# A change to a kernel

A Trainium2 kernel in raw Bass. Each change is traced through the code before it is run; then its result is given, and at the end why.

## The inputs

From the reference program:

~~~python
D_MODEL = 1024
BATCH = 1
SEQ = 512
DEPTH = 2
N_META = 16
EXPAND = 2
D_INNER = EXPAND * D_MODEL
N_A = DEPTH // 2
N_B = DEPTH - N_A
GLA_HEADS = 4
GLA_DK_TOTAL = D_INNER // 2
GLA_HEAD_K = GLA_DK_TOTAL // GLA_HEADS
GLA_HEAD_V = D_INNER // GLA_HEADS
GLA_GATE_RANK = 16
GLA_GATE_NORMALIZER = 16.0
GLA_CHUNK = 16
GLA_IN_COLS = 2 * GLA_DK_TOTAL + D_INNER + GLA_GATE_RANK + D_INNER
FOX_HEADS = 16
FOX_HEAD_DIM = D_INNER // FOX_HEADS
FOX_BLOCK = 128
FOX_IN_COLS = 2 * D_INNER
KV_COLS = 2 * D_INNER + FOX_HEADS
RMS_EPS = 1e-6
NEG_INF = -1e30
kernel_name = "gla_fox_yoco_meta_hybrid"
_drawn_inputs = setup_inputs
def setup_inputs(seed: int = 0) -> dict:
    key = jax.random.key(seed)
    ks = jax.random.split(key, 16)
    f32 = jnp.float32
    nrm = lambda k, shape, scale: jax.random.normal(k, shape, f32) * scale
    return {
        "x": nrm(ks[0], (BATCH, SEQ, D_MODEL), 1.0),
        "meta_tokens": nrm(ks[1], (N_META, D_MODEL), 1.0),
        "norm_g": 1.0 + nrm(ks[2], (DEPTH, D_MODEL), 0.02),
        "gla_w_in": nrm(ks[3], (N_A, D_MODEL, GLA_IN_COLS), D_MODEL ** -0.5),
        "gla_w_gate_up": nrm(ks[4], (N_A, GLA_GATE_RANK, GLA_DK_TOTAL), GLA_GATE_RANK ** -0.5),
        "gla_b_gate": nrm(ks[5], (N_A, GLA_DK_TOTAL), 0.02),
        "gla_head_norm_g": 1.0 + nrm(ks[6], (N_A, GLA_HEAD_V), 0.02),
        "gla_w_out": nrm(ks[7], (N_A, D_INNER, D_MODEL), 0.5 * D_INNER ** -0.5),
        "kv_norm_g": 1.0 + nrm(ks[8], (D_MODEL,), 0.02),
        "fox_w_kv": nrm(ks[9], (D_MODEL, KV_COLS), D_MODEL ** -0.5),
        "fox_b_forget": nrm(ks[10], (FOX_HEADS,), 0.02),
        "fox_w_in": nrm(ks[11], (N_B, D_MODEL, FOX_IN_COLS), D_MODEL ** -0.5),
        "fox_w_out": nrm(ks[12], (N_B, D_INNER, D_MODEL), 0.5 * D_INNER ** -0.5),
        "final_norm_g": 1.0 + nrm(ks[13], (D_MODEL,), 0.02),
    }
def setup_inputs(seed=0):
    import zlib
    import numpy as np
    out = dict(_drawn_inputs(seed))
    spreads = {}
    factors = {'norm_g': 4.274,
     'gla_b_gate': 8.0,
     'gla_head_norm_g': 8.0,
     'kv_norm_g': 8.0,
     'fox_b_forget': 8.0,
     'final_norm_g': 2.746}
    for name, (base, spread) in spreads.items():
        noise = np.random.default_rng([zlib.crc32(name.encode()), seed]).standard_normal(out[name].shape)
        drawn = base * np.exp(spread * noise) if base else spread * noise
        out[name] = __import__('jax').numpy.asarray(drawn.astype(out[name].dtype))
    for name, factor in factors.items():
        out[name] = (out[name] * factor).astype(out[name].dtype)
    return out
~~~

## The kernel

This version passes the check below. Parts that the changes do not touch are left out, as marked.

~~~python
import concourse.bass as bass
from concourse import mybir
from contextlib import ExitStack
F32 = mybir.dt.float32
F32R = mybir.dt.float32r
I32 = mybir.dt.int32
ALU = mybir.AluOpType
ACT = mybir.ActivationFunctionType
AX = mybir.AxisListType
P = 128
D_MODEL = 1024
D_INNER = 2 * D_MODEL
META = 16
SEQ = 512
T = META + SEQ
HALF = T // 2
KT = D_MODEL // P
BLK = 128
NBLK = SEQ // BLK
BANK = 512
# ... lines 21 to 26 left out
RANK = 16
# ... lines 28 to 30 left out
EPS = 1e-6
LO_RING, HI_RING = 6, 4
AHEAD = 3
C_IDENT, C_BELOW, C_NEG, C_RESET = 0, 128, 256, 384
C_HEAD = C_RESET + T
C_ONES = C_HEAD + FOX_HEADS
C_ALL = C_ONES + P
G_NORM0, G_KV, G_NORM1, G_FIN, B_GATE, G_HEAD, B_F, V_ALL = 0, 8, 16, 24, 32, 40, 44, 45
# ... lines 39 to 60 left out
HS = SEQ // 2
WARM = 12
R_HI, R_MID, R_LO, R_ALL = 0, 32, 64, 64 + META
ROOT_AT, CUM_AT = 272, 432
def gla_strips(h):
    return [f"Q{h}0", f"Q{h}1", f"K{h}0", f"K{h}1", f"V{h}0", f"R{h}0", f"V{h}1", f"R{h}1", f"V{h}2", f"R{h}2", f"V{h}3", f"R{h}3"]
def gla_jobs(h):
    first = ["Q00", "Q01", "K00", "G00", "G01"] if h == 0 else [f"Q{h}0", f"G{h}1", f"Q{h}1", f"K{h}0"]
    return (first + [f"K{h}1", f"V{h}0", f"R{h}0", f"X{h}0", f"V{h}1", f"R{h}1", f"V{h}2", f"A{h}0", f"X{h}1", f"R{h}2",
                     f"A{h}1", f"X{h}2", f"V{h}3", f"A{h}2", f"X{h}3", f"R{h}3", f"A{h}3"] + ([f"G{h + 1}0"] if h + 1 < GLA_HEADS else []))
# ... lines 71 to 74 left out
JOBS = (["LOW"] + [j for h in range(GLA_HEADS) for j in gla_jobs(h)] + [f"W{d}" for d in range(KT)]
        + ["k0", "LOWF", "q0", "v0", "x0", "v1"] + [j for h in range(FOX_HEADS) for j in fox_step(h)] + [f"w{d}" for d in range(KT)])
JOB = {j: n for n, j in enumerate(JOBS)}
# ... lines 78 to 88 stand in the diff
        _slots += 1
    _same = [j for j in PLACE if PLACE[j] == PLACE[_job]]
    BEFORE[_job] = _same[-2] if len(_same) > 1 else None
# ... lines 92 to 96 left out
def span(j):
    return BLK * j, min(BLK, T - BLK * j)
def two(ap):
    return ap.rearrange("p (h n) -> p h n", h=2)
def program(nc, xT, consts, vecs, w_low, w_up, w_all, w_f, out):
    with ExitStack() as c:
        def sb(name, shape, dt=F32, on=c):
            return on.enter_context(nc.sbuf_tensor(name, shape, dt))
        def sem(name):
            return c.enter_context(nc.semaphore(name))
# ... lines 107 to 113 stand in the diff
            raw = sb("raw", [P, LO_RING, CH], F32, one)
        y_lo = sb("y_lo", [P, YT, T], F32R)
        w_lo = sb("w_lo", [P, LO_RING, CH], F32R)
        w_hi = sb("w_hi", [P, HI_RING, CH], F32R)
        with ExitStack() as one:
            sq = sb("sq", [P, 2, T], F32, one)
        sum_parts = sb("sum_parts", [P, 2, T], F32R)
        ones_r = sb("ones_r", [P, P], F32R)
        acc = sb("acc", [P, T])
        rstd = sb("rstd", [P, T])
        rtok = sb("rtok", [P, NBLK + 1])
        f_raw = sb("f_raw", [P, KT, RANK])
        f_w = sb("f_w", [P, KT, RANK])
        zeros = sb("zeros", [P, P])
        with ExitStack() as one:
# ... lines 129 to 143 left out
            qm = sb("qm", [P, CT, META], F32, one)
            km = sb("km", [P, CT, META], F32, one)
# ... lines 146 to 149 left out
            gsr = sb("gsr", [P, 2, T], F32, one)
            with ExitStack() as two_:
                g_hi = sb("g_hi", [P, A_ALL], F32R, two_)
# ... lines 153 to 159 stand in the diff
                zl = sb("zl", [P, KT, T], F32R, two_)
            with ExitStack() as two_:
                z_hi = sb("z_hi", [P, YT, SEQ], F32R, two_)
                sb("z_rest", [P, YT * META], F32, two_)
                with ExitStack() as three:
                    y_hi = sb("y_hi", [P, YT, T], F32R, three)
                with ExitStack() as three:
# ... lines 167 to 178 left out
                    tot = sb("tot", [P, NBLK], F32, three)
                    inv = sb("inv", [P, NBLK], F32, three)
                    sb("f_rest", [P, 2 * KT * T - 2 * SEQ - 2 * T - 2 * (NBLK + 1) * P - SUB_ALL - NBLK * FOX_HEADS - 2 * AF_ALL - PR_W[1] - 3 * NBLK], F32, three)
# ... lines 182 to 188 stand in the diff
        fb, f_a, f_t, f_u = (y[0:FOX_HEADS, i, :] for i in (15, 14, 13, 12))
# ... lines 190 to 195 stand in the diff
        ident = cst[:, C_IDENT:C_IDENT + P]
        below = cst[:, C_BELOW:C_BELOW + P].bitcast(I32)
        above = cst[:, C_NEG:C_NEG + P]
        reset = cst[:, C_RESET:C_RESET + T]
        ones = cst[:, C_ONES:C_ONES + P]
        def bank(b, c0=0, c1=BANK, p0=0, p1=P):
            return psum[p0:p1, b * BANK + c0:b * BANK + c1]
        def halves(b, rows=P):
            return psum[0:rows, b * BANK:(b + 2) * BANK].rearrange("p (h n) -> p h n", h=2)[:, :, 0:HALF]
        def slot(job):
            return PLACE[job]
# ... lines 207 to 209 left out
        x_loaded = [sem(f"x_loaded{k}") for k in range(KT)]
        w_loaded = [sem(f"w_loaded{n}") for n in range(LO_RING)]
        ones_loaded = sem("ones_loaded")
        first_loaded, first_hi, first_lo = (sem(n) for n in ("first_loaded", "first_hi", "first_lo"))
        vec_loaded, low_loaded, cst_loaded, up_loaded, f_loaded, stored = (
            sem(n) for n in ("vec_loaded", "low_loaded", "cst_loaded", "up_loaded", "f_loaded", "stored"))
        hi_made, lo_made = sem("hi_made"), sem("lo_made")
        job_done, half_done, sums_done, score_done, rtok_done, prob_done = (
# ... lines 218 to 225 stand in the diff
            sem(n) for n in ("g_read", "g_abs", "g_exp", "g_ln", "g_min", "g_log", "g_cum", "dif_made", "exp_made", "mul_made"))
        masked, ghi_made, glo_made, hsq_made, hacc_made, y_made, yn_made, yhi_made, ylo_made = (
            sem(n) for n in ("masked", "ghi_made", "glo_made", "hsq_made", "hacc_made", "y_made", "yn_made", "yhi_made", "ylo_made"))
# ... lines 229 to 234 stand in the diff
            sem(n) for n in ("f_copied", "f_sum", "f_logit", "f_abs", "f_exp", "f_ln", "f_min", "f_log", "f_cum", "cum_done",
                             "cum_made", "sums_kept", "sub_made", "pads"))
        sub_loaded = [sem(f"sub_loaded{b}") for b in range(NBLK)]
        kf_made, khi_made, klo_made, qf_made, qhi_made, qlo_made, biased = (
            sem(n) for n in ("kf_made", "khi_made", "klo_made", "qf_made", "qhi_made", "qlo_made", "biased"))
        fvt_made, fvhi_made, fvlo_made, fr_made, fsilu_made = (
            sem(n) for n in ("fvt_made", "fvhi_made", "fvlo_made", "fr_made", "fsilu_made"))
        max_made, prob_made, inv_made, prob_scaled, ahi_made, alo_made, fy_made, zhi_made, zlo_made = (
            sem(n) for n in ("max_made", "prob_made", "inv_made", "prob_scaled", "ahi_made", "alo_made", "fy_made", "zhi_made", "zlo_made"))
        o_made, osq_made, oacc_made, scaled, final_made, tail_done = (
            sem(n) for n in ("o_made", "osq_made", "oacc_made", "scaled", "final_made", "tail_done"))
        def wait_slot(pe, job):
            b = BEFORE[job]
            if b is None:
# ... lines 249 to 255 stand in the diff
                h, n = int(b[1]), int(b[2])
                if kind == "G":
                    pe.wait_ge(g_read, 2 * h + n + 1)
                elif kind == "Q":
                    pe.wait_ge(q_made, 2 * h + n + 1)
                elif kind == "K":
                    pe.wait_ge(k_made, 2 * h + n + 1)
                elif kind == "V":
# ... lines 264 to 288 left out
        def wait_chunk_used(eng, n):
            name = CHUNKS[n]
            if name[0] not in "Ww":
                eng.wait_ge(job_done, JOB[name] + 1)
            elif name[2] == "b":
                eng.wait_ge(job_done, JOB[name[0:2]] + 1)
            else:
                eng.wait_ge(half_done, int(name[1]) + 1 + (KT if name[0] == "w" else 0))
        def done(eng, job):
            eng.wait_ge(job_done, JOB[job] + 1)
        block = c.enter_context(nc.Block())
        @block.sync
        def _(sp):
# ... lines 302 to 305 left out
            for k in range(KT):
                sp.dma_start(hT[:, k, :], xT[:, k, :]).then_inc(x_loaded[k], 16)
# ... lines 308 to 312 left out
            sp.dma_start(ones, consts[:, C_ONES:C_ALL]).then_inc(ones_loaded, 16)
            load(2)
            sp.dma_start(cst[:, 0:C_ONES], consts[:, 0:C_ONES]).then_inc(cst_loaded, 16)
            load(3)
            sp.dma_start(f_raw[:], w_f).then_inc(f_loaded, 16)
            sp.wait_ge(up_hi, 1)
            sp.wait_ge(g_stack_zeroed, 1)
            for r in (R_HI, R_MID):
                sp.dma_start(up_stack[r:r + RANK, :].bitcast(F32), up_h.bitcast(F32)).then_inc(up_stacked, 16)
            sp.wait_ge(up_lo, 1)
            sp.dma_start(up_stack[R_LO:R_LO + RANK, :].bitcast(F32), up_l.bitcast(F32)).then_inc(up_stacked, 16)
            def spread_sums(h):
# ... lines 325 to 330 left out
                for b in range(NBLK):
                    n = KEYS[b]
                    sp.dma_start(sub[:, SUB_AT[b]:SUB_AT[b] + n], sums[h:h + 1, 0:n].to_broadcast([P, n])).then_inc(sub_loaded[b], 16)
# ... lines 334 to 339 left out
            for half in range(2):
                c0 = half * HS
                for d in range(0, KT, 2):
                    sp.wait_ge(final_made, (half * KT + d) // 2 + 1)
                    sp.dma_start(out[:, d:d + 2, c0:c0 + HS], hT[:, d:d + 2, META + c0:META + c0 + HS]).then_inc(stored, 16)
            sp.wait_ge(stored, 16 * KT)
        @block.gpsimd
        def _(pool):
            nc.gpsimd.memset(y_lo[0:R_ALL, 12:15, :].bitcast(F32), 0.0).then_inc(g_stack_zeroed, 1)
            pool.wait_ge(cst_loaded, 16)
            for h in range(FOX_HEADS):
                for b in range(NBLK):
                    pool.wait_ge(sub_loaded[b], 16 * (h + 1))
                    diag = sub[:, SUB_AT[b] + KEYS[b] - BLK:SUB_AT[b] + KEYS[b]]
                    nc.gpsimd.tensor_tensor(diag, diag, above, ALU.add).then_inc(sub_made, 1)
        @block.scalar
        def _(act):
            def split(n):
                if n >= len(CHUNKS):
                    return
                act.wait_ge(w_loaded[n % LO_RING], 16 * (n // LO_RING + 1))
                if n >= HI_RING:
                    wait_chunk_used(act, n - HI_RING)
                nc.scalar.activation(w_hi[:, n % HI_RING, :], raw[:, n % LO_RING, :], ACT.Copy).then_inc(hi_made, 1)
            def ahead(name):
                split(CHUNK[name] + AHEAD)
            def root(name, n_values):
                n = ROOTS.index(name)
# ... lines 368 to 382 stand in the diff
                nc.scalar.activation(xh[:, k, :], hT[:, k, :], ACT.Copy, scale=vec[:, G_NORM0 + k:G_NORM0 + k + 1]).then_inc(xh_made, 1)
                if k == 0:
                    act.wait_ge(first_loaded, 16)
                    nc.scalar.activation(w_hi[:, 0, 0:CH // 2], raw[:, 0, 0:CH // 2], ACT.Copy).then_inc(first_hi, 1)
                if k == 2:
                    act.wait_ge(w_loaded[0], 16)
                    nc.scalar.activation(w_hi[:, 0, CH // 2:CH], raw[:, 0, CH // 2:CH], ACT.Copy).then_inc(hi_made, 1)
# ... lines 390 to 406 stand in the diff
            def gate_abs(h, t):
                act.wait_ge(g_read, 2 * h + t + 1)
                if h:
                    act.wait_ge(mul_made, (h - 1) * len(MULS) + MULS.index("qj0") + 1)
                col = B_GATE + h * CT + t
                nc.scalar.activation(s1[:, t, :], s2[:, t, :], ACT.Abs, bias=vec[:, col:col + 1]).then_inc(g_abs, 1)
            def gate_log(h):
                act.wait_ge(g_abs, 2 * h + 2)
                nc.scalar.activation(s1[:], s1[:], ACT.Exp, scale=-1.0).then_inc(g_exp, 1)
                act.wait_ge(g_exp, h + 1)
                nc.scalar.activation(s1[:], s1[:], ACT.Ln, bias=1.0).then_inc(g_ln, 1)
            def dif(h, name):
                act.wait_ge(dif_made, h * len(DIFS) + DIFS.index(name) + 1)
            def gla_value(h, v):
# ... lines 421 to 423 left out
                nc.scalar.activation(two(gvt2[v % 2]), halves(slot(f"V{h}{v}")), ACT.Copy).then_inc(vt_made, 1)
            def decays(h):
# ... lines 426 to 428 left out
                nc.scalar.activation(qd[:], s1[:, :, 0:SEQ], ACT.Exp, scale=1 / GATE_NORM).then_inc(exp_made, 1)
                nc.scalar.activation(kd[:], s1[:, :, 0:SEQ], ACT.Exp, scale=-1 / GATE_NORM).then_inc(exp_made, 1)
# ... lines 431 to 433 left out
                nc.scalar.activation(q32[:, 1], v[:, 1, :, 1, :], ACT.Exp, scale=1 / GATE_NORM).then_inc(exp_made, 1)
                nc.scalar.activation(k32[:, 0], v[:, 0, :, 0, :], ACT.Exp, scale=-1 / GATE_NORM)
                nc.scalar.activation(k32[:, 1], v[:, 1, :, 0, :], ACT.Exp, scale=-1 / GATE_NORM).then_inc(exp_made, 1)
# ... lines 437 to 439 left out
                nc.scalar.activation(q64[:, 1], v[:, 1, :, 1, :], ACT.Exp, scale=1 / GATE_NORM).then_inc(exp_made, 1)
                nc.scalar.activation(k64[:, 0], v[:, 0, :, 0, :], ACT.Exp, scale=-1 / GATE_NORM)
                nc.scalar.activation(k64[:, 1], v[:, 1, :, 0, :], ACT.Exp, scale=-1 / GATE_NORM).then_inc(exp_made, 1)
                dif(h, "end")
                nc.scalar.activation(kb[:], s2[:, :, 0:SEQ], ACT.Exp, scale=-1 / GATE_NORM).then_inc(exp_made, 1)
                act.wait_ge(exp_made, h * len(EXPS) + EXPS.index("k64") + 1)
                nc.scalar.activation(s1[:, :, BLK:T], b_[:, :, BLK:T], ACT.Exp, scale=1 / GATE_NORM).then_inc(exp_made, 1)
                nc.scalar.activation(eb[:], b_[:, :, BLK - 1:SEQ:BLK], ACT.Exp, scale=1 / GATE_NORM).then_inc(exp_made, 1)
                nc.scalar.activation(qm[:], b_[:, :, SEQ:T], ACT.Exp, scale=1 / GATE_NORM).then_inc(exp_made, 1)
                nc.scalar.activation(km[:], b_[:, :, SEQ:T], ACT.Exp, scale=-1 / GATE_NORM).then_inc(exp_made, 1)
            def gla_values_hi(h, v):
# ... lines 451 to 453 left out
                act.wait_ge(rtok_made, 2)
                if n:
                    done(act, f"A{h}{v - 1}" if v else f"A{h - 1}3")
                if n == 0:
                    act.wait_ge(stack_zeroed, 1)
# ... lines 459 to 466 left out
            def gla_square(h, v):
# ... lines 468 to 470 left out
                elif h:
                    act.wait_ge(hacc_made, 3 * h)
                    act.wait_ge(rstd_made, h + 1)
                else:
                    act.wait_ge(rstd_made, 1)
                nc.scalar.activation(sq[:, v % 2, :], joined(slot(f"A{h}{v}")), ACT.Square).then_inc(hsq_made, 1)
            def gla_scores_hi(h):
# ... lines 478 to 480 left out
                nc.scalar.activation(g_hi[:, 0:400], bank(4, 0, 400), ACT.Copy).then_inc(ghi_made, 1)
                act.wait_ge(masked, 3 * h + 1)
                nc.scalar.activation(g_hi[:, 400:800], bank(5, 0, 400), ACT.Copy).then_inc(ghi_made, 1)
                act.wait_ge(masked, 3 * h + 2)
                nc.scalar.activation(g_hi[:, 800:1200], bank(6, 0, 400), ACT.Copy).then_inc(ghi_made, 1)
                act.wait_ge(masked, 3 * h + 3)
                nc.scalar.activation(g_hi[:, 1200:1344], bank(7, 0, 144), ACT.Copy).then_inc(ghi_made, 1)
                if h == 0:
                    act.wait_ge(stack_zeroed, 2)
                nc.scalar.activation(g_hi[R_LO:R_ALL, A_LAST:A_ALL], bank(7, 144, 160, 0, META), ACT.Copy)
                nc.scalar.activation(g_hi[R_HI:META, A_LAST:A_ALL], bank(7, 144, 160, 0, META), ACT.Copy).then_inc(ghi_made, 1)
            def head_sum_hi(h):
                act.wait_ge(hacc_made, 3 * h + 3)
                nc.scalar.activation(sum_parts[:, 0, :], acc[:], ACT.Copy).then_inc(sum_hi, 1)
            def y_high(h):
                act.wait_ge(yn_made, 2 * h + 2)
                act.wait_ge(score_done, GLA_HEADS)
                for i in range(4 * h, 4 * h + 4):
# ... lines 499 to 505 stand in the diff
                    gate_abs(0, 1)
                    ahead("K01")
# ... lines 508 to 550 left out
                if h == 0:
                    act.wait_ge(ones_loaded, 16)
                    nc.scalar.activation(ones_r[:], ones, ACT.Copy).then_inc(ones_made, 1)
# ... lines 554 to 638 left out
            nc.scalar.activation(f_t, f_t, ACT.Exp, scale=-1.0).then_inc(f_exp, 1)
            keys_hi(0)
            act.wait_ge(f_exp, 1)
            nc.scalar.activation(f_t, f_t, ACT.Ln, bias=1.0).then_inc(f_ln, 1)
# ... lines 643 to 682 left out
            for d in range(KT - 1):
# ... lines 684 to 688 left out
                nc.scalar.activation(sq[:, d % 2, 0:SEQ], hT[:, d, META:T], ACT.Square).then_inc(osq_made, 1)
                nc.scalar.activation(hT[:, d, META:T], hT[:, d, META:T], ACT.Copy, scale=vec[:, G_FIN + d:G_FIN + d + 1]).then_inc(scaled, 1)
# ... lines 691 to 696 left out
            for half in range(2):
                cols = slice(META + half * HS, META + half * HS + HS)
                act.wait_ge(o_made, KT + half)
# ... lines 700 to 706 stand in the diff
                if n >= len(CHUNKS):
                    return
                dve.wait_ge(hi_made, n + 1)
                nc.vector.tensor_tensor(w_lo[:, n % LO_RING, :], raw[:, n % LO_RING, :], w_hi[:, n % HI_RING, :].bitcast(F32),
                                        ALU.subtract).then_inc(lo_made, 1)
            def ahead(name):
                split(CHUNK[name] + AHEAD)
            def tt(out, a, b, op, made):
                nc.vector.tensor_tensor(out, a, b, op).then_inc(made, 1)
            def inverse(name, dst):
                n = ROOTS.index(name)
# ... lines 718 to 728 stand in the diff
                                               op0=ALU.mult, op1=ALU.subtract).then_inc(xl_made, 1)
                if k == 0:
                    dve.wait_ge(first_hi, 1)
                    tt(w_lo[:, 0, 0:CH // 2], raw[:, 0, 0:CH // 2], w_hi[:, 0, 0:CH // 2].bitcast(F32), ALU.subtract, first_lo)
                if k == 2:
                    dve.wait_ge(hi_made, 1)
                    tt(w_lo[:, 0, CH // 2:CH], raw[:, 0, CH // 2:CH], w_hi[:, 0, CH // 2:CH].bitcast(F32), ALU.subtract, lo_made)
# ... lines 736 to 741 stand in the diff
                    tt(acc[:], sq[:, 0, :], sq[:, 1, :], ALU.add, added)
                else:
# ... lines 744 to 752 stand in the diff
                if h:
                    dve.wait_ge(exp_made, h * len(EXPS))
                tt(two(s2[:, t, :]), halves(slot(f"G{h}{t}")), two(rstd[:]), ALU.mult, g_read)
            def gate_min(h, t):
                dve.wait_ge(g_abs, 2 * h + t + 1)
                col = B_GATE + h * CT + t
                nc.vector.tensor_scalar(s2[:, t, :], s2[:, t, :], vec[:, col:col + 1], 0.0, ALU.add, ALU.min).then_inc(g_min, 1)
            def gate_sums(h):
# ... lines 761 to 764 left out
                for t in range(CT):
                    nc.vector.tensor_tensor_scan(b_[:, t, :], reset, s2[:, t, :], 0.0, ALU.mult, ALU.add).then_inc(g_cum, 1)
# ... lines 767 to 786 left out
            def muls_q(h):
# ... lines 788 to 801 left out
                for j in (3, 2, 1, 0):
                    t0, w = span(j + 1)
# ... lines 804 to 846 left out
            def gla_mask(h):
                dve.wait_ge(score_done, h + 1)
                nc.vector.copy_predicated(bank(5, 0, BLK), below, zeros[:]).then_inc(masked, 1)
# ... lines 850 to 852 left out
                nc.vector.copy_predicated(bank(7, 144, 160, 0, META), below[0:META, 0:META], zeros[0:META, 0:META]).then_inc(masked, 1)
# ... lines 854 to 862 left out
            def gla_out(h, v):
# ... lines 864 to 866 left out
                nc.vector.scalar_tensor_tensor(y[:, n, :], joined(slot(f"A{h}{v}")), vec[:, G_HEAD + v:G_HEAD + v + 1], gsr[:, v % 2, :],
                                               op0=ALU.mult, op1=ALU.mult).then_inc(y_made, 1)
                if v == 1:
                    dve.wait_ge(sums_done, h + 1)
# ... lines 871 to 878 left out
            def head_norm(h):
                inverse(f"h{h}", acc[:])
                dve.wait_ge(rstd_made, h + 2)
                dve.wait_ge(y_made, 4 * h + 4)
                for i in (4 * h, 4 * h + 2):
                    tt(y[:, i:i + 2, :], y[:, i:i + 2, :], acc[:].rearrange("p (a n) -> p a n", a=1).to_broadcast([P, 2, T]), ALU.mult, yn_made)
            def y_low(h):
                for i in range(4 * h, 4 * h + 4):
                    dve.wait_ge(yhi_made, i + 1)
                    tt(y_lo[:, i, :], y[:, i, :], y_hi[:, i, :].bitcast(F32), ALU.subtract, ylo_made)
            for h in range(GLA_HEADS):
# ... lines 890 to 898 stand in the diff
                    ahead("Q01")
                    gate_min(0, 0)
                    gla_key(0, 0)
                    ahead("K00")
                    gate_min(0, 1)
                    nc.vector.memset(gv_hi[0:R_ALL, NBLK, :].bitcast(F32), 0.0).then_inc(stack_zeroed, 1)
                    nc.vector.memset(g_hi[0:R_ALL, A_LAST:A_ALL].bitcast(F32), 0.0).then_inc(stack_zeroed, 1)
                    dve.wait_ge(cst_loaded, 16)
# ... lines 907 to 919 left out
                if h:
                    ahead(f"Q{h}1")
                    ahead(f"K{h}0")
                decays(h)
                if h:
                    ahead(f"K{h}1")
                else:
                    gla_gate(0, 0)
# ... lines 928 to 937 stand in the diff
                gla_values_lo(h, 0)
                ahead(f"R{h}0")
                ahead(f"V{h}1")
# ... lines 941 to 971 left out
            for d in range(KT):
# ... lines 973 to 977 left out
                if d == 1:
                    dve.wait_ge(sums_done, 5)
# ... lines 980 to 985 left out
                nc.vector.scalar_tensor_tensor(zl[:, d, :], hT[:, d, :], vec[:, G_KV + d:G_KV + d + 1], zh[:, d, :].bitcast(F32),
                                               op0=ALU.mult, op1=ALU.subtract).then_inc(zl_made, 1)
# ... lines 988 to 990 left out
                nc.vector.scalar_tensor_tensor(x2l[:, d, :], hT[:, d, META:T], vec[:, G_NORM1 + d:G_NORM1 + d + 1], x2h[:, d, :].bitcast(F32),
                                               op0=ALU.mult, op1=ALU.subtract).then_inc(x2l_made, 1)
            H = FOX_HEADS
            nc.vector.memset(fv_hi[0:R_ALL, NBLK, :].bitcast(F32), 0.0).then_inc(stack_zeroed, 1)
            nc.vector.memset(a_hi[0:R_ALL, AF_AT[NBLK]:AF_ALL].bitcast(F32), 0.0).then_inc(stack_zeroed, 1)
# ... lines 996 to 1051 left out
            def scale_probs(h):
                for b in range(NBLK):
# ... lines 1054 to 1057 left out
                    nc.vector.reciprocal(inv[:, b:b + 1], tot[:, b:b + 1]).then_inc(inv_made, 1)
                    dve.wait_ge(inv_made, n)
                    v = pr[b][:, 0:KEYS[b]]
                    nc.vector.tensor_scalar(v, v, inv[:, b:b + 1], None, ALU.mult).then_inc(prob_scaled, 1)
# ... lines 1062 to 1082 left out
            dve.wait_ge(rstd_made, 6)
# ... lines 1084 to 1096 left out
            nc.vector.tensor_scalar(fb, fb, vec[0:H, B_F:B_F + 1], 0.0, ALU.add, ALU.min).then_inc(f_min, 1)
# ... lines 1098 to 1102 left out
            dve.wait_ge(f_min, 1)
            tt(f_t, fb, f_t, ALU.subtract, f_log)
            dve.wait_ge(f_log, 1)
# ... lines 1106 to 1112 stand in the diff
            ahead("v1")
            fox_values_lo(0)
            dve.wait_ge(cum_done, 1)
# ... lines 1116 to 1176 left out
            def last_diagonal(half):
                dve.wait_ge(tail_rooted, half + 1)
                nc.vector.reciprocal(t_inv[:, 2 * half:2 * half + 2], t_root[:, 2 * half:2 * half + 2]).then_inc(tail_root, 1)
                dve.wait_ge(tail_root, half + 1)
                for b in range(2):
                    n = 2 * half + b
                    nc.vector.tensor_scalar(t_diag[:, n * BLK:n * BLK + BLK], ident, t_inv[:, n:n + 1], None, ALU.mult).then_inc(tail_diag, 1)
# ... lines 1184 to 1203 left out
        def _(pe):
# ... lines 1205 to 1217 left out
            def whole(job):
                o = halves(slot(job))
                return [(o[:, 0, :], 0, HALF), (o[:, 1, :], HALF, T)]
            def strip(job, x, before=None):
                w = weights(job)
                wait_slot(pe, job)
                project(whole(job), w, x, range(KT), 0, KT - 1, before).then_inc(job_done, 1)
            def strip_late(job, x):
# ... lines 1226 to 1237 stand in the diff
                    i = nc.tensor.matmul(halves(4)[:, h, :], ones, acc[:, h * HALF:(h + 1) * HALF], start=True, stop=True)
                i.then_inc(sums_done, 1)
            def head_sum(h):
# ... lines 1241 to 1243 left out
                for n in range(2):
                    for part in range(2):
                        i = nc.tensor.matmul(halves(4)[:, n, :], ones_r[:], sum_parts[:, part, n * HALF:(n + 1) * HALF], start=part == 0, stop=part == 1)
                i.then_inc(sums_done, 1)
            def rstd_by_token():
                for b in range(NBLK + 1):
                    t0, w = span(b)
                    i = nc.tensor.transpose(bank(4, ROOT_AT + 32 * b, ROOT_AT + 32 * b + 32, 0, w), rstd[0:32, t0:t0 + w], ident[0:32, 0:32])
                i.then_inc(rtok_done, 1)
            def transposed(job, src):
                x = slot(job)
                wait_slot(pe, job)
# ... lines 1256 to 1258 left out
                i.then_inc(job_done, 1)
            PARTS = ((0, 0), (0, 1), (1, 0))
            x1 = (xh[:], xl[:])
            def gate_logits(h, t):
                job = f"G{h}{t}"
                wait_slot(pe, job)
# ... lines 1265 to 1267 left out
                i.then_inc(job_done, 1)
            def gla_scores(h):
                pe.wait_ge(mul_made, (h + 1) * len(MULS))
                pe.wait_ge(rooted, h + 1)
# ... lines 1272 to 1302 left out
                mm(bank(SC_LAST[0], SC_LAST[1], SC_LAST[1] + META, 0, META), km, qm).then_inc(score_done, 1)
            def gla_attend(h, v):
                job = f"A{h}{v}"
                wait_slot(pe, job)
# ... lines 1307 to 1310 left out
                for a, b in PARTS:
                    nc.tensor.matmul(bank(x, BANK - BLK, BANK), vs[a][:, 0, :], gs[b][:, A_DIAG[0]:A_DIAG[0] + BLK], start=a == b == 0, stop=a == 1)
                for a, b in PARTS:
                    nc.tensor.matmul(bank(x + 1, 0, 400), vs[a][:, 0, :], gs[b][:, A_OFF[0]:A_OFF[0] + 400], start=a == b == 0, stop=False)
                for j in range(1, NBLK):
                    w = BLK + OFF_W[j]
                    for a, b in PARTS:
                        nc.tensor.matmul(bank(x + 1, 400 - w, 400), vs[a][:, j, :], gs[b][:, A_DIAG[j]:A_DIAG[j] + w], start=False, stop=False)
                nc.tensor.matmul(bank(x + 1, 384, 400), gv_hi[0:R_ALL, NBLK, :], g_hi[0:R_ALL, A_LAST:A_ALL], start=False, stop=True).then_inc(job_done, 1)
# ... lines 1320 to 1352 stand in the diff
                transposed(f"X{h}{v}", gvt2[v % 2])
            for h in range(GLA_HEADS):
                if h:
                    strip(f"Q{h}0", x1)
# ... lines 1357 to 1371 stand in the diff
                strip(f"R{h}1", x1)
                gla_scores(h)
                strip(f"V{h}2", x1)
                gla_attend(h, 0)
                gla_transposed(h, 1)
                strip(f"R{h}2", x1)
                gla_attend(h, 1)
                gla_transposed(h, 2)
                strip(f"V{h}3", x1)
# ... lines 1381 to 1399 left out
            out_part(0, "b", range(12, 16), 15, y_ready).then_inc(job_done, 1)
            out_part(1, "b", range(8, 16), 15).then_inc(job_done, 1)
            for d in range(2, KT):
                wait_slot(pe, f"W{d}")
                out_part(d, "a", range(0, 8), 15).then_inc(half_done, 1)
                out_part(d, "b", range(8, 16), 15).then_inc(job_done, 1)
# ... lines 1406 to 1408 left out
            project(whole("k0"), w, xk, range(0, KT - 2), 0, KT - 1, lambda k: pe.wait_ge(zl_made, k + 1))
            pe.wait_ge(facc_made, KT - 1)
            sum_squares("x2")
# ... lines 1412 to 1423 stand in the diff
            pe.wait_ge(rstd_made, 6)
            pe.wait_ge(f_sum, 3)
            rstd_by_token()
            def sums_by_token(k):
# ... lines 1428 to 1430 left out
                if k == 4:
                    pe.wait_ge(f_cum, 1)
                    pe.wait_ge(rtok_made, 4)
# ... lines 1434 to 1439 left out
            def fox_scores(h):
# ... lines 1441 to 1445 left out
                else:
                    pe.wait_ge(rtok_made, 4)
# ... lines 1448 to 1473 left out
            def fox_attend(h):
                job = f"a{h}"
                wait_slot(pe, job)
# ... lines 1477 to 1525 left out
            def last_sums(half, src, start, stop):
                for b in range(2):
                    t0 = half * HS + b * BLK
# ... lines 1529 to 1549 left out
def kernel(x, meta_tokens, norm_g, gla_w_in, gla_w_gate_up, gla_b_gate, gla_head_norm_g, gla_w_out, kv_norm_g,
# ... lines 1551 to 1558 left out
    def strip(w, c0, n=P):
        return w[:, c0:c0 + n].reshape(KT, P, n).transpose(1, 0, 2).reshape(P, KT * n)
# ... lines 1561 to 1564 left out
    half = D_INNER // 2
# ... lines 1566 to 1572 left out
        elif name[0] in "QKVR":
# ... lines 1574 to 1579 left out
    vec = np.zeros((P, V_ALL), np.float32)
# ... lines 1581 to 1612 left out
~~~

## The check

Each version is built for the chip and then run in the instruction-level simulator with its race detector on. The run must end, and the outputs must be finite and agree with the reference within bounds. A version can fail by a data race, a semaphore race, a deadlock, NaN or inf, wrong values, a read of memory that it has not written, or a refusal by the build. The simulator fills memory that was never written with NaN and refuses most reads of bytes that still belong to an earlier tile. The race detector takes semaphore waits and drains, with what follows from them, as order. Queue order serves between TensorE's matmuls and transposes, except in the row-tile case below; on another engine it does not order a compute instruction's write after an earlier compute instruction's read, whatever the distance. It also counts as data races, when nothing orders them, two engines on one PSUM bank and 32-partition quadrant, reads included; two matmuls from different row tiles of one tiling mode into one bank and quadrant; and two Pool instructions in which different Q7 cores both read or both write the same 16 partitions, the cores being counted from each operand's start partition. A wait on an engine's compute instruction covers its earlier compute instructions. Most reads of SBUF or PSUM bytes last written under another tensor's name are refused, padding included.

## Change 1, to the kernel above

~~~diff
--- before.py
+++ after.py
@@ -78,11 +78,11 @@
 PLACE, BEFORE = {}, {}
 _slots = 0
 for _job in JOBS:
-    if _job[0] == "A" or _job in ("G00", "G01"):
+    if _job[0] == "A" or _job in ("LOW", "G00", "G01"):
         PLACE[_job] = 4
     elif _job[0] == "a":
         PLACE[_job] = 7
-    elif _job[0] in "XG" or _job in ("LOW", "K00", "LOWF"):
+    elif _job[0] in "XG" or _job in ("K00", "LOWF"):
         PLACE[_job] = 6
     else:
         PLACE[_job] = 2 * (_slots % 2)
@@ -107,7 +107,8 @@
         psum = c.enter_context(nc.psum_tensor("psum", [P, 8 * BANK], F32))
         cst = sb("cst", [P, C_ALL])
         vec = sb("vec", [P, V_ALL])
-        eps = sb("eps", [P, 1])
+        eps_all = sb("eps", [P, NBLK + 2])
+        eps = eps_all[:, 0:1]
         hT = sb("hT", [P, KT, T])
         with ExitStack() as one:
             y = sb("y", [P, YT, T], F32, one)
@@ -153,7 +154,7 @@
                 g_lo = sb("g_lo", [P, A_ALL], F32R, two_)
             with ExitStack() as two_:
                 low_raw = sb("low_raw", [P, KT, RANK], F32, two_)
-                low_w = sb("low_w", [P, KT, 48], F32R, two_)
+                low_w = sb("low_w", [P, KT, RANK], F32, two_)
         with ExitStack() as one:
             with ExitStack() as two_:
                 zh = sb("zh", [P, KT, T], F32R, two_)
@@ -182,7 +183,7 @@
                     x2h = sb("x2h", [P, KT, SEQ], F32R, three)
                     x2l = sb("x2l", [P, KT, SEQ], F32R, three)
                     pr = [sb(f"pr{b}", [P, PR_W[b]], F32, three) if b != 1 else pr1 for b in range(NBLK)]
-        glow, glow_b = y[0:RANK, 11, :], y[0:RANK, 8, :]
+        glow, glow_groups = y[0:RANK, 11, :], [y[0:RANK, i, :] for i in (8, 7, 6)]
         up, up_h, up_l = y[:, 9, 0:P], y_lo[:, 10, 0:P], y_lo[:, 10, P:2 * P]
         g_stack = y_lo[0:R_ALL, 12, :]
         up_stack = y_lo[0:R_ALL, 13:15, :].rearrange("p a n -> p (a n)")[:, 0:D_INNER // 2]
@@ -190,6 +191,8 @@
         fkf = acc
         gvt2 = (gvt[:], y[:, YT - 1, :])
         t_root, t_inv = rstd[:, 0:4], rstd[:, 4:8]
+        n_root, n_rest = eps_all[:, 1:NBLK + 1], eps_all[0:META, NBLK + 1:NBLK + 2]
+        n_diag = sq[:, 0, :]
         t_diag = sq[:, 0, 0:SEQ]
         fsr, fvt = sq[:, 0, 0:SEQ], sq[:, 1, :]
         z_lo = y_lo[:, :, 0:SEQ]
@@ -218,8 +221,8 @@
             sem(n) for n in ("job_done", "half_done", "sums_done", "score_done", "rtok_done", "prob_done"))
         xh_made, xl_made, squared, added, rooted, rstd_made, rtok_made = (
             sem(n) for n in ("xh_made", "xl_made", "squared", "added", "rooted", "rstd_made", "rtok_made"))
-        low_hi, low_lo, f_w_made, zeroed, stack_zeroed, g_stack_zeroed, glow_copied, glow_summed, glow_hi, glow_lo, up_hi, up_lo, up_stacked = (
-            sem(n) for n in ("low_hi", "low_lo", "f_w_made", "zeroed", "stack_zeroed", "g_stack_zeroed", "glow_copied", "glow_summed", "glow_hi", "glow_lo", "up_hi", "up_lo", "up_stacked"))
+        low_made, f_w_made, zeroed, stack_zeroed, g_stack_zeroed, glow_copied, glow_summed, glow_hi, glow_lo, up_hi, up_lo, up_stacked = (
+            sem(n) for n in ("low_made", "f_w_made", "zeroed", "stack_zeroed", "g_stack_zeroed", "glow_copied", "glow_summed", "glow_hi", "glow_lo", "up_hi", "up_lo", "up_stacked"))
         q_made, k_made, vt_made, r_made, silu_made, vhi_made, vlo_made = (
             sem(n) for n in ("q_made", "k_made", "vt_made", "r_made", "silu_made", "vhi_made", "vlo_made"))
         g_read, g_abs, g_exp, g_ln, g_min, g_log, g_cum, dif_made, exp_made, mul_made = (
@@ -229,6 +232,7 @@
         h_made, zh_made, zl_made, x2h_made, x2l_made = (sem(n) for n in ("h_made", "zh_made", "zl_made", "x2h_made", "x2l_made"))
         fsq_made, facc_made = sem("fsq_made"), sem("facc_made")
         ones_made, sum_hi, sum_lo = sem("ones_made"), sem("sum_hi"), sem("sum_lo")
+        norm_spread, diag_made = sem("norm_spread"), sem("diag_made")
         tail_summed, tail_rooted, tail_root, tail_diag, tail_spread = (
             sem(n) for n in ("tail_summed", "tail_rooted", "tail_root", "tail_diag", "tail_spread"))
         f_copied, f_sum, f_logit, f_abs, f_exp, f_ln, f_min, f_log, f_cum, cum_done, cum_made, sums_kept, sub_made, pads = (
@@ -249,7 +253,7 @@
                 return
             kind = b[0]
             if b == "LOW":
-                pe.wait_ge(glow_summed, 1)
+                pe.wait_ge(glow_summed, 3)
             elif b == "LOWF":
                 pe.wait_ge(f_sum, 3)
             elif kind in "GQKVRXA":
@@ -368,15 +372,12 @@
                 act.wait_ge(sums_done, n + 1)
                 if n:
                     act.wait_ge(rstd_made, n)
-                nc.scalar.activation(two(sq[:, 0, :]), halves(4), ACT.Sqrt, scale=1.0 / n_values, bias=eps[:]).then_inc(rooted, 1)
+                nc.scalar.activation(two(sq[:, 0, :]), halves(4), ACT.Sqrt, scale=1.0 / n_values, bias=eps).then_inc(rooted, 1)
             act.dma_start(vec[:], vecs).then_inc(vec_loaded, 16)
             act.dma_start(low_raw[:], w_low).then_inc(low_loaded, 16)
             act.dma_start(up, w_up.rearrange("r (a n) -> (r a) n", n=P)).then_inc(up_loaded, 16)
             act.wait_ge(zeroed, 2)
-            nc.scalar.activation(rtok[:, 0:1], eps[:], ACT.Sqrt)
-            act.wait_ge(low_loaded, 16)
-            act.wait_ge(zeroed, 3)
-            nc.scalar.activation(low_w[:, :, 0:RANK], low_raw[:], ACT.Copy).then_inc(low_hi, 1)
+            nc.scalar.activation(rtok[:, 0:1], eps, ACT.Sqrt)
             act.wait_ge(vec_loaded, 16)
             for k in range(KT):
                 act.wait_ge(x_loaded[k], 16)
@@ -390,17 +391,28 @@
             act.wait_ge(up_loaded, 16)
             nc.scalar.activation(up_h, up, ACT.Copy).then_inc(up_hi, 1)
             split(1)
+            split(2)
             for k in range(KT):
                 if k >= 2:
                     act.wait_ge(added, max(1, k - 2))
                 nc.scalar.activation(sq[:, k % 2, :], hT[:, k, :], ACT.Square).then_inc(squared, 1)
             done(act, "LOW")
-            nc.scalar.activation(two(glow_b), psum[32:32 + RANK, slot("LOW") * BANK:(slot("LOW") + 2) * BANK].rearrange("p (h n) -> p h n", h=2)[:, :, 0:HALF],
-                                 ACT.Copy).then_inc(glow_copied, 1)
-            split(2)
+            def glow_group(n):
+                r = 32 * (n + 1)
+                nc.scalar.activation(two(glow_groups[n]), psum[r:r + RANK, slot("LOW") * BANK:(slot("LOW") + 2) * BANK].rearrange("p (h n) -> p h n", h=2)[:, :, 0:HALF],
+                                     ACT.Copy).then_inc(glow_copied, 1)
+            glow_group(0)
             act.wait_ge(zeroed, 2)
-            root("x", D_MODEL)
-            act.wait_ge(glow_summed, 1)
+            act.wait_ge(sums_done, 1)
+            nc.scalar.activation(n_root, bank(4, ROOT_AT, ROOT_AT + NBLK), ACT.Sqrt, scale=1.0 / D_MODEL, bias=eps)
+            nc.scalar.activation(n_rest, bank(4, ROOT_AT + NBLK, ROOT_AT + NBLK + 1, 0, META), ACT.Sqrt, scale=1.0 / D_MODEL, bias=eps[0:META]).then_inc(rooted, 1)
+            glow_group(1)
+            glow_group(2)
+            split(3)
+            act.wait_ge(norm_spread, 1)
+            nc.scalar.activation(rstd[:, 0:SEQ], bank(4), ACT.Copy)
+            nc.scalar.activation(rstd[:, SEQ:T], bank(5, 0, META), ACT.Copy).then_inc(rstd_made, 1)
+            act.wait_ge(glow_summed, 3)
             act.wait_ge(g_stack_zeroed, 1)
             for r in (R_HI, R_LO):
                 nc.scalar.activation(g_stack[r:r + RANK, :], glow, ACT.Copy).then_inc(glow_hi, 1)
@@ -499,7 +511,6 @@
                     nc.scalar.activation(y_hi[:, i, :], y[:, i, :], ACT.Copy).then_inc(yhi_made, 1)
             for h in range(GLA_HEADS):
                 if h == 0:
-                    ahead("Q00")
                     ahead("Q01")
                     gate_abs(0, 0)
                     ahead("K00")
@@ -700,7 +711,7 @@
                 nc.scalar.activation(sq[:, d % 2, half * HS:half * HS + HS], hT[:, d, cols], ACT.Square).then_inc(osq_made, 1)
                 nc.scalar.activation(hT[:, d, cols], hT[:, d, cols], ACT.Copy, scale=vec[:, G_FIN + d:G_FIN + d + 1]).then_inc(scaled, 1)
                 act.wait_ge(tail_summed, half + 1)
-                nc.scalar.activation(t_root[:, 2 * half:2 * half + 2], psum[:, (4 + half) * BANK + HS:(6 + half) * BANK + HS + 1:2 * BANK], ACT.Sqrt, scale=1.0 / D_MODEL, bias=eps[:]).then_inc(tail_rooted, 1)
+                nc.scalar.activation(t_root[:, 2 * half:2 * half + 2], psum[:, (4 + half) * BANK + HS:(6 + half) * BANK + HS + 1:2 * BANK], ACT.Sqrt, scale=1.0 / D_MODEL, bias=eps).then_inc(tail_rooted, 1)
         @block.vector
         def _(dve):
             def split(n):
@@ -718,11 +729,10 @@
                 dve.wait_ge(rooted, n + 1)
                 nc.vector.reciprocal(dst, sq[:, 0, :]).then_inc(rstd_made, 1)
             nc.vector.memset(zeros[:], 0.0).then_inc(zeroed, 1)
-            nc.vector.memset(eps[:], EPS).then_inc(zeroed, 1)
-            nc.vector.memset(low_w[:].rearrange("p k n -> p (k n)").bitcast(F32), 0.0).then_inc(zeroed, 1)
-            dve.wait_ge(low_hi, 1)
-            tt(low_w[:, :, 32:48], low_raw[:], low_w[:, :, 0:RANK].bitcast(F32), ALU.subtract, low_lo)
+            nc.vector.memset(eps, EPS).then_inc(zeroed, 1)
             dve.wait_ge(vec_loaded, 16)
+            dve.wait_ge(low_loaded, 16)
+            tt(low_w[:], low_raw[:], vec[:, G_NORM0:G_NORM0 + KT].rearrange("p (k n) -> p k n", n=1).to_broadcast([P, KT, RANK]), ALU.mult, low_made)
             for k in range(KT):
                 dve.wait_ge(xh_made, k + 1)
                 nc.vector.scalar_tensor_tensor(xl[:, k, :], hT[:, k, :], vec[:, G_NORM0 + k:G_NORM0 + k + 1], xh[:, k, :].bitcast(F32),
@@ -736,6 +746,7 @@
             dve.wait_ge(up_hi, 1)
             tt(up_l, up, up_h.bitcast(F32), ALU.subtract, up_lo)
             split(1)
+            split(2)
             for k in range(1, KT):
                 dve.wait_ge(squared, k + 1)
                 if k == 1:
@@ -744,9 +755,20 @@
                     dve.wait_ge(added, k - 1)
                     tt(acc[:], acc[:], sq[:, k % 2, :], ALU.add, added)
             dve.wait_ge(glow_copied, 1)
-            tt(two(glow), halves(slot("LOW"), RANK), two(glow_b), ALU.add, glow_summed)
-            split(2)
-            inverse("x", rstd[:])
+            tt(two(glow), halves(slot("LOW"), RANK), two(glow_groups[0]), ALU.add, glow_summed)
+            dve.wait_ge(rooted, 1)
+            nc.vector.reciprocal(rtok[:, 0:NBLK], n_root).then_inc(rtok_made, 1)
+            nc.vector.reciprocal(rtok[0:META, NBLK:NBLK + 1], n_rest).then_inc(rtok_made, 1)
+            dve.wait_ge(cst_loaded, 16)
+            dve.wait_ge(rtok_made, 2)
+            nc.vector.tensor_scalar(n_diag[0:META, SEQ:T], ident[0:META, 0:META], rtok[0:META, NBLK:NBLK + 1], None, ALU.mult)
+            tt(n_diag[:, 0:SEQ].rearrange("p (b n) -> p b n", n=BLK), ident.rearrange("p (a n) -> p a n", a=1).to_broadcast([P, NBLK, BLK]),
+               rtok[:, 0:NBLK].rearrange("p (b n) -> p b n", n=1).to_broadcast([P, NBLK, BLK]), ALU.mult, diag_made)
+            for n in (1, 2):
+                dve.wait_ge(glow_copied, n + 1)
+                dve.wait_ge(glow_summed, n)
+                tt(glow, glow, glow_groups[n], ALU.add, glow_summed)
+            split(3)
             dve.wait_ge(rstd_made, 1)
             def gate_read(h, t):
                 done(dve, f"G{h}{t}")
@@ -890,9 +912,8 @@
                 if h == 0:
                     gla_query(0, 0)
                     dve.wait_ge(glow_hi, 1)
-                    dve.wait_ge(glow_summed, 1)
+                    dve.wait_ge(glow_summed, 3)
                     tt(g_stack[R_MID:R_MID + RANK, :], glow, g_stack[R_HI:R_HI + RANK, :].bitcast(F32), ALU.subtract, glow_lo)
-                    ahead("Q00")
                     gate_read(0, 0)
                     gla_query(0, 1)
                     gate_read(0, 1)
@@ -928,10 +949,6 @@
                 muls_q(h)
                 if h:
                     ahead(f"V{h}0")
-                if h == 0:
-                    dve.wait_ge(rtok_done, 1)
-                    nc.vector.tensor_copy(rtok[:, 0:NBLK], bank(4, ROOT_AT, ROOT_AT + NBLK * 32).rearrange("p (b n) -> p b n", n=32)[:, :, 0]).then_inc(rtok_made, 1)
-                    nc.vector.tensor_copy(rtok[0:META, NBLK:NBLK + 1], bank(4, ROOT_AT + 128, ROOT_AT + 129, 0, META)).then_inc(rtok_made, 1)
                 if h:
                     gla_gate(h, 0)
                 muls_k(h)
@@ -1106,7 +1123,7 @@
             nc.vector.tensor_tensor_scan(fb, ones[0:H, 0:1].to_broadcast([H, T]), f_t, 0.0, ALU.mult, ALU.add).then_inc(f_cum, 1)
             ahead("q0")
             queries_lo(0)
-            dve.wait_ge(rtok_done, 2)
+            dve.wait_ge(rtok_done, 1)
             nc.vector.tensor_copy(rtok[:, 0:NBLK], bank(4, ROOT_AT, ROOT_AT + NBLK * 32).rearrange("p (b n) -> p b n", n=32)[:, :, 0]).then_inc(rtok_made, 1)
             nc.vector.tensor_copy(rtok[0:META, NBLK:NBLK + 1], bank(4, ROOT_AT + 128, ROOT_AT + 129, 0, META)).then_inc(rtok_made, 1)
             ahead("v0")
@@ -1226,12 +1243,12 @@
                 w = weights(job)
                 wait_slot(pe, job)
                 project([(bank(slot(job)), 0, SEQ)], w, x, range(KT), 0, KT - 1).then_inc(job_done, 1)
-            def low_rank(job, w, x, k):
-                o = halves(slot(job), 48)
-                for part in range(2):
-                    for h in range(2):
-                        i = nc.tensor.matmul(o[:, h, :], w[:, k, :], x[part][:, k, h * HALF:(h + 1) * HALF],
-                                             start=k == part == 0, stop=k == KT - 1 and part == 1)
+            def low_rank(job, w, ktiles):
+                for h in range(2):
+                    for k in ktiles:
+                        r = 32 * (k % 4)
+                        i = nc.tensor.matmul(bank(slot(job) + h, 0, HALF, r, r + RANK), w[:, k, :], hT[:, k, h * HALF:(h + 1) * HALF],
+                                             start=k < 4, stop=k >= 4)
                 return i
             def sum_squares(name):
                 for h in range(2):
@@ -1320,33 +1337,46 @@
             pe.wait_ge(zeroed, 1)
             for n in range(WARM):
                 nc.tensor.matmul(bank(2, 0, P), zeros[:], zeros[:], start=True, stop=True)
-            pe.wait_ge(low_lo, 1)
             w = [m[:, 0, :].rearrange("p (k n) -> p k n", n=P) for m in (w_hi, w_lo)]
             for k in range(KT):
+                if k == 2:
+                    pe.wait_ge(low_made, 1)
+                    for n in range(4):
+                        pe.wait_ge(x_loaded[n], 16)
+                    low_rank("LOW", low_w[:], range(0, 4))
+                if k == 6:
+                    for n in range(4, KT):
+                        pe.wait_ge(x_loaded[n], 16)
+                    low_rank("LOW", low_w[:], range(4, KT)).then_inc(job_done, 1)
                 pe.wait_ge(xl_made, k + 1)
-                i = low_rank("LOW", low_w[:], x1, k)
-                if k == KT - 1:
-                    i.then_inc(job_done, 1)
                 if k == 0:
                     pe.wait_ge(first_lo, 1)
                 if k == KT // 2:
                     pe.wait_ge(lo_made, 1)
                 i = project(whole("Q00"), w, x1, range(k, k + 1), 0, KT - 1)
             i.then_inc(job_done, 1)
-            def sum_input(k):
-                if k == KT - 1:
+            def first_norm(k):
+                if k == 2:
                     pe.wait_ge(ones_loaded, 16)
                     pe.wait_ge(added, KT - 1)
-                    sum_squares("x")
-            strip("Q01", x1, sum_input)
+                    for b in range(NBLK + 1):
+                        t0, n = span(b)
+                        i = nc.tensor.matmul(bank(4, ROOT_AT + b, ROOT_AT + b + 1, 0, n), acc[:, t0:t0 + n], ones[:, 0:1], start=True, stop=True)
+                    i.then_inc(sums_done, 1)
+                if k == 5:
+                    pe.wait_ge(diag_made, 1)
+                    pe.wait_ge(glow_copied, 3)
+                    nc.tensor.matmul(bank(4), ones, n_diag[:, 0:SEQ], start=True, stop=True)
+                    nc.tensor.matmul(bank(5, 0, META), ones[0:META, :], n_diag[0:META, SEQ:T], start=True, stop=True).then_inc(norm_spread, 1)
+            strip("Q01", x1)
             def first_gates(k):
-                if k == 1:
+                if k == 2:
                     pe.wait_ge(glow_hi, 2)
                     pe.wait_ge(glow_lo, 1)
                     pe.wait_ge(up_stacked, 16 * 3)
-                    pe.wait_ge(rooted, 1)
+                    pe.wait_ge(rstd_made, 1)
                     gate_logits(0, 0)
-                if k == 4:
+                if k == 5:
                     gate_logits(0, 1)
             def gla_transposed(h, v):
                 pe.wait_ge(vt_made, 4 * h + v + 1)
@@ -1357,15 +1387,11 @@
                     gate_logits(h, 1)
                     head_sum(h - 1)
                     strip(f"Q{h}1", x1)
-                strip(f"K{h}0", x1)
+                strip(f"K{h}0", x1, None if h else first_norm)
                 strip(f"K{h}1", x1, None if h else first_gates)
                 strip(f"V{h}0", x1)
                 if h == 0:
                     pe.wait_ge(cst_loaded, 16)
-                    pe.wait_ge(k_made, 1)
-                    pe.wait_ge(rstd_made, 1)
-                    pe.wait_ge(g_read, 2)
-                    rstd_by_token()
                 strip(f"R{h}0", x1)
                 gla_transposed(h, 0)
                 strip(f"V{h}1", x1)
@@ -1412,12 +1438,7 @@
             project(whole("k0"), w, xk, range(KT - 2, KT), 0, KT - 1, lambda k: pe.wait_ge(zl_made, k + 1)).then_inc(job_done, 1)
             pe.wait_ge(f_w_made, 1)
             wait_slot(pe, "LOWF")
-            for half in range(2):
-                for k in range(KT):
-                    r = 32 * (k % 4)
-                    i = nc.tensor.matmul(bank(slot("LOWF") + half, 0, HALF, r, r + RANK), f_w[:, k, :], hT[:, k, half * HALF:(half + 1) * HALF],
-                                         start=k < 4, stop=k >= 4)
-            i.then_inc(job_done, 1)
+            low_rank("LOWF", f_w[:], range(KT)).then_inc(job_done, 1)
             pe.wait_ge(x2l_made, KT)
             strip_late("q0", xq)
             strip("v0", xk)
~~~

### Trace

1. Hunks, in the diff's order.
   - PLACE: LOW moves from slot 6 (banks 6, 7) to slot 4 (banks 4, 5).
   - `eps` becomes column 0 of a six-column tensor; the rest holds `n_root` and `n_rest`.
   - `low_w` becomes F32 `[P, KT, RANK]`.
   - `glow_b` becomes three groups, in y rows 8, 7 and 6. `n_diag` is placed on `sq[:, 0, :]`.
   - Semaphores: `low_made`, `norm_spread` and `diag_made` are new; `low_hi` and `low_lo` are gone.
   - `wait_slot` after LOW needs `glow_summed` 3.
   - ACT: early `split(2)`, three `glow_group` copies, square roots from bank 4, `rstd` copied from banks 4 and 5.
   - DVE: `low_w` product, first glow sum, reciprocals into `rtok`, diagonals, glow sums 2 and 3; the later `rtok` copies go.
   - `rtok_done` is awaited at 1 instead of 2.
   - PE: `low_rank` in four column groups, `first_norm` inside K00, `first_gates` at k 2 and 5, the first `rstd_by_token` removed.

2. PLACE. The list for slot 4 begins LOW, G00, G01, A00. `BEFORE["G00"]` is LOW, so G00 waits for `pe.wait_ge(glow_summed, 3)`. In slot 6 K00 is now first, so `BEFORE["K00"]` is None and K00 waits for no earlier reader. Q01 is the first job at slot 2, also with none. `_slots` does not count LOW in either version, so the other places stand.

3. `low_rank`. For k = 0 the output is partitions 0..15, for k = 3 it is 96..111, and k = 4..7 return to the same partitions with `start=False`. All use K = 128, so one row tile; each start clears its own quadrant of banks 4 and 5. The second call adds to set bits. Operands are both fp32: `low_w` and `hT`. `hT` is covered by `pe.wait_ge(x_loaded[n], 16)` for all eight n, and `low_w` by `low_made` 1. The product waits for `vec_loaded` and `low_loaded`. Sound.

4. Job order. LOW increments `job_done` at k = 6 of the Q00 loop and Q00 after it, which agrees with JOBS. `done(act, "LOW")` at 1 is met only by LOW.

5. First norm, PE side. In K00 at k = 2:
   `pe.wait_ge(ones_loaded, 16)`, `pe.wait_ge(added, KT - 1)`, then five matmuls into `bank(4, ROOT_AT + b, ROOT_AT + b + 1, 0, n)`. For b = 0..3 n = 128, so bank 4 is written in all four quadrants. Does anything order these writes after the LOW readers of bank 4?

6. The readers. ACT, after the eighth square, runs `done(act, "LOW")` and `glow_group(0)`, reading `psum[32:48]` in banks 4 and 5: bank 4, quadrant 1. DVE, after the seventh `added`, runs `dve.wait_ge(glow_copied, 1)` and `tt(two(glow), halves(slot("LOW"), RANK), ...)`: bank 4, quadrant 0. Both come later in their queues than the instructions counted by `added` = 7. That wait proves squares 1..8 and sums 1..7 finished; it proves nothing of the copy or the glow sum.

7. Other waits PE may have passed by then. Q01 and K00 have `BEFORE` None. Their weights are chunks 1 and 2 of `gla_strips(0)`; the body of `weights` is left out, but the splits that make those chunks, `split(1)` and `split(2)`, now stand before the squares on ACT and before the adds on DVE. So `hi_made` or `lo_made` at 3 leads to instructions earlier than the two reads. The next split, `split(3)`, follows them and belongs to K01. `xl_made`, `first_lo` and `ones_loaded` are earlier still. `glow_copied` 3 is awaited at k = 5 only, three k-steps after the writes. No printed line closes the gap.

8. Could the order run the other way, the reads waiting for the writes? `glow_group(0)` waits for LOW only, and the DVE sum for `glow_copied` 1 only; `sums_done` is awaited by ACT after `glow_group(0)`. Hence the accesses are unordered in both directions. The Trainium skill's PSUM page has two engines on one bank and quadrant collide even at different columns, so columns 0..263 against 272..276 do not excuse it.

9. A second pair follows from the same hole. ACT's `nc.scalar.activation(n_root, bank(4, ROOT_AT, ROOT_AT + NBLK), ...)` reads bank 4 on all partitions after `sums_done` 1. DVE's first glow sum reads bank 4, quadrant 0, and no wait of ACT covers `glow_summed` 1 there. Reads against reads on one bank and quadrant count.

10. The spread at k = 5. `diag_made` covers DVE's earlier glow sum, and `glow_copied` 3 covers all ACT copies and the square roots before them. The writes to banks 4 and 5 are ordered. G00 then waits for `rstd_made` 1, so the `rstd` copies have left banks 4 and 5. This part holds.

11. DVE chain. The reciprocals read `n_root` after `rooted` 1; `dve.wait_ge(rtok_made, 2)` comes before the diagonals, and also covers DVE's earlier reads of `sq[:, 0, :]`. The glow sums 2 and 3 wait for `glow_summed` 1 and 2. The ACT warm-up write of `rtok[:, 0:1]` precedes `rooted`. `rtok_made` keeps its count of 2 here and 4 later, and `rtok_done` now reaches 1 only once, in agreement with the changed wait.

12. Deadlock. K00 k = 2 needs `added` 7, which needs only ACT's squares. K00 k = 5 needs `diag_made`, which needs `sums_done` 1 from k = 2. K01 needs `split(3)`, which on DVE comes after the three glow sums and before `rstd_made`; those need the ACT copies only. ACT's `split(3)` precedes its wait for `norm_spread`, which K00 supplies. `split(3)` is below HI_RING = 4, so it has no chunk wait. No cycle appears.

13. Weighing. Timing may keep the accesses apart, since the strip Q01 lies between LOW and the sums, but between engines the detector accepts only waits and drains, with what follows from them, as order. The unordered pairs in bank 4 (PE sums against the ACT copy and the DVE glow sum; ACT square root against the DVE glow sum) do not depend on values. The forecast is a data race on PSUM bank 4 during K00's `first_norm`.

Verdict before the run: it fails with a data race (chance of passing: 7 in 100).

### Result

The version failed with a data race.

~~~text
PsumBankConflict: PSUM bank conflict (core 0): PE WRITE(psum) and the earlier DVE READ(psum) both use PSUM bank 4, partitions 0-31, and nothing orders them: the earlier instruction is DVE instruction #24 and engine PE is only synchronized with DVE instructions through #23.
Prior Instruction I-2304 : DVE TensorTensor wait:S[glow_copied]>=1 out=[dt.float32@y_set+5808:[[8448, 16], [1, 528]]] in=[dt.float32@psum_set+2048:[[4096, 16], [512, 2], [1, 264]], dt.float32@y_set+4224:[[8448, 16], [1, 528]]] op=AluOpType.add  update:S[glow_summed]++1
Current Instruction I-4895 :  PE Matmult wait:S[added]>=7 out=[dt.float32@psum_set+2320:[[4096, 128], [1, 1]]] in=[dt.float32@cst_set+928:[[1056, 128], [1, 1]], dt.float32@acc_set:[[528, 128], [1, 128]]] start_tensor_calc=True stop_tensor_calc=True tile_size=(128, 128) tile_position=(0, 0) 
~~~

## Trying a fix

Steps 5 to 7 found this fault. PE I-4895, waiting for added 7, writes bank 4; DVE #24, I-2304, reads partitions 0-31 for the first glow sum, while PE knows DVE only through #23. PE needs glow_summed 1, which also orders the ACT copy and step 9's pair.

~~~diff
--- before.py
+++ after.py
@@ -1360,4 +1360,5 @@
                     pe.wait_ge(ones_loaded, 16)
                     pe.wait_ge(added, KT - 1)
+                    pe.wait_ge(glow_summed, 1)
                     for b in range(NBLK + 1):
                         t0, n = span(b)
~~~

The DVE sum waits for glow_copied 1, so glow_summed 1 orders both reads before PE's sums. ACT's square roots follow sums_done 1 and are thereby ordered after the DVE read. No cycle arises: the first glow sum needs only LOW, the squares and the adds. Increments 2 and 3 come after the first one, so the count is safe. What remains is a second fault in left-out lines, such as another user of a removed semaphore. Chance of passing: 87 in 100.

The patched version passed the check.

The run confirms that one wait, `pe.wait_ge(glow_summed, 1)`, closes the reported race and lets the version pass; the patched version was not run on a chip. The patch cures the fault and gives up only the overlap of the five sums, and of the PE instructions queued behind them, with the first glow sum and `glow_group(0)`. Two wordings need correcting. The glow sum reads partitions 0 to 15 (`[[4096, 16], ...]`); 0-31 is the quadrant. It also needs more than "only LOW, the squares and the adds": `dve.wait_ge(up_hi, 1)` and `split(2)` precede it.

## Why change 1 failed

The rule that two engines may not meet in one bank and quadrant without order, whatever the columns, comes from the check and the Trainium skill's PSUM page. Before the change LOW lay in banks 6 and 7, so bank 4 had no such reader.

On a chip the write and the read may overlap, since both can start just after the seventh add; the PSUM page then gives an error and wrong data (not run).

The trace in hindsight. Two clauses of step 12 are wrong by the printed lines. `added` 7 does not need "only ACT's squares", since the adds also stand in DVE's queue behind `dve.wait_ge(low_loaded, 16)`, which a DMA supplies. Glow sums 2 and 3 do not need "the ACT copies only", since they stand in DVE's queue behind `dve.wait_ge(rooted, 1)`, `dve.wait_ge(cst_loaded, 16)` and `dve.wait_ge(rtok_made, 2)`. K00 supplies `sums_done` for `rooted` before K01 needs `split(3)`, so step 12's conclusion stands. Steps 5 to 7 decided it.

The first result settles the PE write against the DVE read. Step 6's other pair, ACT's `glow_group(0)` against the PE write, and step 9's pair, ACT's square roots against the DVE glow sum, were not reported. Both follow from the printed lines, and in the patched version the wait for `glow_summed` 1 orders both. Step 7 relied on the omitted `weights` body and the chunk table. The patched version leaves the lines of steps 10 to 12 as they were, apart from the added wait at k = 2, and its pass agrees with their conclusions.

To carry over. When a job moves to another PSUM slot, list every fixed bank number used near it and check that each access there by another engine, in the same bank and quadrant, is ordered before or after each of the job's writes and reads. Either order serves for this rule: `glow_group(1)` and `glow_group(2)` read LOW after the five sums and are ordered by `sums_done`. A wait on an engine's earlier instruction does not cover the reader queued behind it.
